# A change to a kernel

A Trainium2 kernel in raw Bass. Each change is traced through the code before it is run; then its result is given, and at the end why.

## The inputs

From the reference program:

~~~python
D_MODEL = 1024
BATCH = 1
SEQ = 256
DEPTH = 1
GLA_HEADS = 4
GLA_DK = D_MODEL // 16
GLA_DV = D_MODEL // 8
GLA_LOWRANK = 16
GLA_TAU = 16.0
GLA_CHUNK = 64
MOBA_HEADS = 4
MOBA_DH = 128
MOBA_BLOCK = 256
MOBA_TOPK = 3
MOBA_QCHUNK = 32
NUM_BUCKETS = 32
MAX_DISTANCE = 128
MAX_EXACT = NUM_BUCKETS // 2
D_FF = 2816
FFN_RES = 0.5
EPS = 1e-6
N_MOD = 9
GLA_QK_W = GLA_HEADS * GLA_DK
GLA_V_W = GLA_HEADS * GLA_DV
MOBA_W = MOBA_HEADS * MOBA_DH
IN_SIZES = (GLA_QK_W, GLA_QK_W, GLA_V_W, GLA_LOWRANK, GLA_V_W, MOBA_W, MOBA_W, MOBA_W, D_MODEL, D_MODEL)
IN_WIDTH = sum(IN_SIZES)
GDN_HEADS = 4
GDN_HEAD_DIM = 128
MLSTM_HEADS = 4
MLSTM_HEAD_DIM = 128
GDN_W = GDN_HEADS * GDN_HEAD_DIM
MLSTM_W = MLSTM_HEADS * MLSTM_HEAD_DIM
CONV_WIDTH = 4
GDN_CHUNK = 64
MLSTM_CHUNK = 64
PROJ_SIZES = (3 * GDN_W, GDN_W, GDN_HEADS, GDN_HEADS,
              2 * MLSTM_W, MLSTM_W, MLSTM_W, MLSTM_HEADS, MLSTM_HEADS)
PROJ_DIM = sum(PROJ_SIZES)
MEM_TOKENS = 256
XA_HEADS = 4
def setup_inputs(seed=0):
    out = dict(first_inputs(seed))
    for name, value in second_inputs(seed + 1).items():
        if name != "x":
            out[name + "_2"] = value
    return out
def setup_inputs(seed=0):
    import zlib
    import numpy as np
    out = dict(_drawn_inputs(seed))
    spreads = {}
    factors = {'b_ada': 4.973,
     'norm_ff1': 5.728,
     'norm_mix': 3.671,
     'b_gla_lr': 7.547,
     'gla_norm': 7.993,
     'rel_bias': 2.795,
     'norm_ff2': 5.901,
     'norm_mix_w_2': 6.364,
     'gdn_norm_w_2': 64.886,
     'mlstm_i_bias_2': 64.0,
     'mlstm_norm_w_2': 200.0,
     'norm_xa_w_2': 37.061,
     'norm_mem_w_2': 31.955,
     'norm_ffn_w_2': 200.0,
     'norm_final_w_2': 183.164}
    for name, (base, spread) in spreads.items():
        noise = np.random.default_rng([zlib.crc32(name.encode()), seed]).standard_normal(out[name].shape)
        drawn = base * np.exp(spread * noise) if base else spread * noise
        out[name] = __import__('jax').numpy.asarray(drawn.astype(out[name].dtype))
    for name, factor in factors.items():
        out[name] = (out[name] * factor).astype(out[name].dtype)
    return out
~~~

## The kernel

This version passes the check below. Parts that the changes do not touch are left out, as marked.

~~~python
import math
from contextlib import ExitStack
import numpy as np
import concourse.bass as bass
from concourse import mybir
F32 = mybir.dt.float32
F32R = mybir.dt.float32r
U32 = mybir.dt.uint32
ALU = mybir.AluOpType
ACT = mybir.ActivationFunctionType
AX = mybir.AxisListType.X
EPS = 1e-6
NEG = -1e30
SLOT = 1024
NRAW = 6
# ... lines 16 to 19 left out
C_SIZE = 640 + 1024 + 128
# ... lines 21 to 42 left out
    def mark(self, ins):
        ins.then_inc(self.sem, 1)
        self.n += 1
        return (self.sem, id(self.sem), self.n)
# ... lines 47 to 52 left out
    def mark(self, ins):
        ins.then_inc(self.sem, 16)
        self.n += 16
        return (self.sem, id(self.sem), self.n)
class Arena:
# ... lines 58 to 60 left out
    def alloc(self, name, n):
        n = (n + 7) // 8 * 8
        assert name not in self.used, name
        self.free_list.sort(key=lambda x: x[0])
        for i in range(len(self.free_list)):
            a0, end, toks, j = self.free_list[i][0], self.free_list[i][0], [], i
            while j < len(self.free_list) and self.free_list[j][0] == end and end - a0 < n:
                end = self.free_list[j][1]
                toks = toks + self.free_list[j][2]
                j += 1
            if end - a0 >= n:
                last = self.free_list[j - 1]
                del self.free_list[i:j]
                if end > a0 + n:
                    self.free_list.append((a0 + n, end, last[2]))
                self.used[name] = (a0, a0 + n)
                return self.t[:, a0:a0 + n], toks
        raise MemoryError(f"{name} {n}: {sorted(self.free_list, key=lambda x: x[0])} {self.used}")
    def free(self, name, *toks):
        a, b = self.used.pop(name)
        self.free_list.append((a, b, [t for t in toks if t is not None]))
class Banks:
    def __init__(self, ps):
        self.ps, self.avail, self.tok = ps, list(range(8)), {}
    def take(self, n=1):
        for i in range(len(self.avail)):
            b = self.avail[i]
            run = [b + k for k in range(n)]
            if all(x in self.avail for x in run):
                for x in run:
                    self.avail.remove(x)
                return b, [self.tok.get(x) for x in run]
# ... lines 93 to 95 left out
    def give(self, b, n, *toks):
        for x in range(b, b + n):
            self.tok[x] = list(toks)
# ... lines 99 to 105 left out
def program(nc, D, out, ctx, tap):
# ... lines 107 to 117 left out
    Ft = sb("Ft", [128, FSIZE])
    ps = ctx.enter_context(nc.psum_tensor("ps", [128, 4096], F32))
    V = Queue(nc.vector, sem("s_v"))
    A = Queue(nc.scalar, sem("s_a"))
    T = Queue(nc.tensor, sem("s_t"))
    P = Queue(nc.gpsimd, sem("s_p"))
    S = Queue(nc.sync, sem("s_s"))
    F = Arena(Ft, FSIZE)
    PB = Banks(ps)
    def load(name, dst, src, q=A, *toks):
        s = DmaSem(sem("d_" + name))
        return s.mark(q(*toks).dma_start(dst, src))
    cst, _ = F.alloc("cst", C_SIZE)
    t_cst = load("cst", cst[:, 0:C_SIZE], D["consts"])
    ident = cst[:, C_ID:C_ID + 128]
# ... lines 133 to 135 left out
    vec, _ = F.alloc("vec", 56)
    vecs = vec.rearrange("p (v k) -> p v k", v=7)
    t_vec = load("vec", vec, D["vecs"])
    cc, _ = F.alloc("cc", 8)
    t_cc = load("cc", cc, D["c"])
    bcol, _ = F.alloc("bcol", 72)
    t_bcol = load("bcol", bcol, D["b_ada_col"])
    bcol9 = bcol.rearrange("p (c k) -> p c k", c=9)
# ... lines 144 to 149 stand in the diff
    def ada(*chunks):
        return [("ada", D["w_ada"][c, k], c, k) for c in chunks for k in range(8)]
    def weave(main, side):
        res, j = [], 0
# ... lines 154 to 187 left out
    cact, _ = F.alloc("cact", 8)
# ... lines 189 to 197 left out
    def free_raw(j, *toks):
        raw_free[j % NRAW] = list(toks)
        freed_raw.add(j)
        pump_loads()
    def prep(j):
        kind = stream[j][0]
        src = raw[:, (j % NRAW) * SLOT:(j % NRAW + 1) * SLOT]
        if kind == "w":
# ... lines 206 to 208 left out
            t1 = A.mark(A(loaded[j], spl_free[p]).activation(hi, src, ACT.Copy))
            t2 = V.mark(V(loaded[j], spl_free[p], t1).tensor_tensor(lo, src, hi.bitcast(F32),
                                                                    ALU.subtract))
            spl_of[j] = (p, hi, lo, [t1, t2])
            free_raw(j, t2)
        elif kind == "ada":
            c, k = stream[j][2:]
            acc = accs[c % 2]
            if k == 0:
                assert c < 2 or c - 2 in ada_done
                t = V.mark(V(loaded[j], t_cact, acc_free[c % 2]).tensor_scalar(
                    acc, src, cact[:, 0:1], None, ALU.mult))
            else:
                t = V.mark(V(loaded[j], ada_tok[c][0]).scalar_tensor_tensor(
                    acc, src, cact[:, k:k + 1], acc, ALU.mult, ALU.add))
            ada_tok[c] = (t, k)
            free_raw(j, t)
        else:
            spl_of[j] = (None, src, None, [loaded[j]])
# ... lines 228 to 248 left out
    def release(slot, tok):
        j, p = slot[0], slot[1]
        if p is None:
            free_raw(j, tok)
        else:
            spl_free[p] = tok
    pump_loads()
    modc, _ = F.alloc("modc", 72)
    modc9 = modc.rearrange("p (c k) -> p c k", c=9)
    gain, _ = F.alloc("gain", 24)
    gain3 = gain.rearrange("p (c k) -> p c k", c=3)
    mod_tok, G, g_tok = {}, {}, {}
    def ada_finish(c):
        acc, ready = accs[c % 2], ada_tok[c][0]
        if c % 3 != 2:
# ... lines 264 to 270 left out
            t = V.mark(V(t, t_bcol).tensor_tensor(modc9[:, c, :], o[:, 0:8], bcol9[:, c, :], ALU.add))
            PB.give(b, 1, t)
            if c % 3 == 1:
                t = V.mark(V(t, t_vec).scalar_tensor_tensor(
                    gain3[:, c // 3, :], modc9[:, c, :], 1.0, vecs[:, (V_FF1, V_MIX, V_FF2)[c // 3], :],
                    ALU.add, ALU.mult))
            mod_tok[c] = t
        else:
            g, w0 = F.alloc(f"G{c // 3}", 1024)
            tb = load(f"bg{c}", g, bc(D["b_ada"][c:c + 1, :], [128, 1024]), P, w0)
# ... lines 281 to 287 left out
            t = V.mark(V(t, tb).tensor_tensor(g, o, g, ALU.add))
            PB.give(b, 2, t)
            if c != 5:
                t = V.mark(V(t).tensor_scalar(g, g, 0.5, None, ALU.mult))
            G[c // 3], g_tok[c // 3] = g, t
        ada_done.add(c)
    def ada_poll():
# ... lines 295 to 323 stand in the diff
        for q in range(4):
            b, w = PB.take()
# ... lines 326 to 334 stand in the diff
            for k in (kk, kk + 1):
                d, oo = u[:, (k - kk) * 256:(k - kk + 1) * 256], o[:, (k - kk) * 256:(k - kk + 1) * 256]
                g1, s1 = gcol[:, k:k + 1], None if scol is None else scol[:, k:k + 1]
                if q % 2:
                    tv = V.mark(V(t, ctok, reads[1]).tensor_scalar(
                        d, oo, g1, s1, ALU.mult, ALU.bypass if s1 is None else ALU.add))
                elif s1 is None:
                    tv = A.mark(A(t, ctok, reads[0]).activation(d, oo, ACT.Copy, scale=g1))
                else:
                    tv = A.mark(A(t, ctok, reads[0]).activation(d, oo, ACT.Identity, scale=g1, bias=s1))
            ta = tv
            PB.give(b, 1, ta, tv)
            ts = split_into(hi[:, q * 512:(q + 1) * 512], lo[:, q * 512:(q + 1) * 512], u, ta, tv, war)
# ... lines 348 to 358 stand in the diff
            a, b = w_hi[:, k * 128:(k + 1) * 128], w_lo[:, k * 128:(k + 1) * 128]
            x, y = x_hi[:, k * 256:(k + 1) * 256], x_lo[:, k * 256:(k + 1) * 256]
            T(wtok, ready[k], war).matmul(o, a, x, start=(k == 0), stop=False)
            T().matmul(o, a, y, start=False, stop=False)
# ... lines 363 to 373 left out
    def proj_col(x_hi, x_lo, ready, evac, n, war=None, after=None):
        for i in range(n):
# ... lines 376 to 380 left out
            if after:
                after()
    def proj_row(x_hi, x_lo, ready, evac, n, after=None):
        for i in range(n):
# ... lines 385 to 387 left out
            for part in range(4):
# ... lines 389 to 393 left out
                if after:
                    after()
# ... lines 396 to 398 left out
        def f(o, t):
            return A.mark(A(t, war).activation(dst, o, ACT.Copy, scale=scale))
        return f
    h_, _ = F.alloc("h", 2048)
# ... lines 403 to 421 stand in the diff
        ap, w = F.alloc(name, n)
        return ap, load(name, ap[:, 0:n], bc(src, [128, n]), P, w)
    mem_kv = {}
    def memory_kv():
# ... lines 426 to 436 left out
        for i in range(2):
            bs = [PB.take() for _ in range(2)]
# ... lines 439 to 448 left out
        mem_kv["tok"] = A.last
    def memory_norm():
        mem_, wm = F.alloc("mem", 2048)
        mem = mem_.rearrange("p (r n) -> p r n", r=2)
        t_mem = load("mem", mem, D["mem"].rearrange("(r p) n -> p r n", p=128), S, wm)
# ... lines 454 to 460 stand in the diff
        while which == 0 and len(ada_done) < 2:
            advance()
            ada_poll()
        ada_poll()
        ready = norm_cols(h, h_tok, gain3[:, g, :], modc9[:, c0, :], [mod_tok[c0], mod_tok[c0 + 1]],
                          name, uhi, ulo, T.last)
        accb, accw = [], []
        for _ in range(4):
# ... lines 469 to 491 left out
        for f in range(22):
# ... lines 493 to 498 left out
            ta = A.mark(A(t, sfree[f % 2]).activation(sg[f % 2][0], o[:, 0:256], ACT.Silu))
            tv = V.mark(V(t, ta, pfree[f % 2]).tensor_tensor(pr[f % 2][0], o[:, 256:512], sg[f % 2][0],
                                                             ALU.mult))
            sfree[f % 2] = tv
            PB.give(b, 1, ta, tv)
            p = f % 4
            hid[f] = split_into(mhi[:, p * 256:(p + 1) * 256], mlo[:, p * 256:(p + 1) * 256],
                                pr[f % 2][0], tv, hfree[p])
# ... lines 507 to 509 left out
            ada_poll()
        down(21)
        m_free = T.last
        ada_poll()
# ... lines 514 to 520 stand in the diff
                PB.give(accb[2 * n + r], 1, tr)
        F.free(f"G{g}", V.last)
        h_tok[0] = toks
# ... lines 524 to 538 stand in the diff
        sq, w = F.alloc("hn_sq" + name, n)
        st, w2 = F.alloc("hn_st" + name, 4 * n_heads)
# ... lines 541 to 550 stand in the diff
        F.free("hn_st" + name, t)
        return t
    def step(gens):
        while gens:
            g = gens.pop(0)
# ... lines 556 to 579 left out
    def make_bias():
# ... lines 581 to 585 left out
        toks = []
# ... lines 587 to 602 left out
        for r, base, off, n in ((0, 255, 0, 128), (1, 127, 128, 256)):
            src = bass.AP(skew.tensor, skew.offset + base, [(2047, 128), (512, 4), (1, n)])
            t2 = s2.mark(A(t, wb).dma_start(b4[:, :, off:off + n], src))
        for off in (0, 256):
            t3 = P.mark(P(t2).affine_select(out=b4[:, :, off:off + 128], in_=b4[:, :, off:off + 128],
# ... lines 608 to 610 left out
    def gla(st):
# ... lines 612 to 624 left out
        ta = A.mark(A(t, w1_).activation(e1, o, ACT.Abs))
        ta = A.mark(A(ta).activation(e1, e1, ACT.Exp, scale=-1.0))
        ta = A.mark(A(ta).activation(e1, e1, ACT.Ln, bias=1.0))
        tv = V.mark(V(t, ta, w).scalar_tensor_tensor(la, o, 0.0, e1, ALU.min, ALU.subtract))
        PB.give(b, 1, tv)
        F.free("e1", tv)
# ... lines 631 to 635 left out
        for d in range(2):
            for r in range(2):
                m = T(tv, t_cst, wb).matmul(o[:, d * 256:(d + 1) * 256], la3[:, r, d * 128:(d + 1) * 128],
# ... lines 639 to 644 left out
        ax_, wx = F.alloc("ax", 512)
        at = at_.rearrange("p (m i) -> p m i", m=8)
        t_at = P.mark(P(w).memset(at_, 0.0))
        yield
        def products(x, y, xt, mask):
# ... lines 650 to 658 left out
            t2 = V.mark(V(t, t_at, t_cst, V.last).copy_predicated(
# ... lines 660 to 664 left out
        _, t_last = products(gq, gk, [st["gq_tok"], st["gk_tok"]], mask8(ident))
# ... lines 666 to 713 left out
        toks = []
# ... lines 715 to 760 left out
    def moba(st):
        mq, mk, mv, b4, bt = st["mq"], st["mk"], st["mv"], st["bias"], st["bias_tok"]
        L_, w = F.alloc("L", 1536)
        L = L_.rearrange("p (h n) -> p h n", h=4)
# ... lines 765 to 783 left out
        for r in range(2):
            for hh in range(4):
                c = slice(128, 384) if r else slice(0, 128)
                k = r * 4 + hh
                ta = A.mark(A(t).activation(L[:, hh, c], L[:, hh, c], ACT.Exp, bias=sm[:, k:k + 1],
                                            accum_out=sm[:, 8 + k:9 + k]))
        t = V.mark(V(ta).reciprocal(sm[:, 16:24], sm[:, 8:16]))
        t1 = V.mark(V(t).tensor_tensor(L[:, :, 0:128], L[:, :, 0:128],
                                       bc(sm[:, 16:20].unsqueeze(2), [128, 4, 128]), ALU.mult))
        t2 = V.mark(V(t).tensor_tensor(L[:, :, 128:384], L[:, :, 128:384],
# ... lines 794 to 829 left out
    wlr, _ = F.alloc("wlr", 256)
    wlr_tok = load("wlr", wlr[0:16, :], D["w_gla_lr"])
    bgl, _ = F.alloc("bgl", 256)
# ... lines 833 to 836 left out
    def block1_mix():
        st = {}
        ada_poll()
        ready = norm_cols(h, h_tok[0], gain3[:, 1, :], modc9[:, 3, :], [mod_tok[3], mod_tok[4]],
                          "mix", uhi, ulo, T.last)
# ... lines 842 to 848 left out
        for r in range(2):
            m = T(t, t_cst, wb).transpose(o[0:16, r * 128:(r + 1) * 128], gr[:, r * 16:r * 16 + 16], ident)
# ... lines 851 to 855 left out
        gq, _, wq = view("gq", 2, 256)
        gk, _, wk = view("gk", 2, 256)
# ... lines 858 to 864 left out
        _, st["gv"], wv = view("gv", 2, 512)
# ... lines 866 to 873 left out
        for nm in ("mq", "mk"):
            _, st[nm], w = view(nm, 4, 256)
# ... lines 876 to 878 left out
            proj_col(uhi, ulo, ready, evm, 4, after=tick)
        _, st["mv"], wm_ = view("mv", 2, 512)
# ... lines 881 to 883 left out
        proj_row(uhi, ulo, ready, evmv, 1, after=tick)
        gens.append(moba(st))
        gog, gog3, w = view("gog", 2, 512)
        gn, tg = row_bc("gn", 128, D["gla_norm"])
# ... lines 888 to 891 left out
        proj_row(uhi, ulo, ready, evg, 1, after=tick)
        st["gog"], st["gog_raw"], st["gn"], st["gn_tok"] = gog, gg, gn, tg
# ... lines 894 to 899 left out
        proj_col(uhi, ulo, ready, evs, 16, after=tick)
# ... lines 901 to 908 left out
        free = [[wp, wg], [wp, wg]]
        mready, war = [], T.last
        for n in range(8):
# ... lines 912 to 914 left out
            for src, sl, c, rt in ((st["oaT"], sa, 0, st["oaT_tok"]), (st["obT"], sm_, 256, st["obT_tok"])):
                for k in range(4):
                    a = sl[2][:, (n % 2) * 512 + k * 128:(n % 2) * 512 + k * 128 + 128]
                    m = T(sl[4], rt, wb).matmul(PB.ap(b)[:, c:c + 256], a, src[:, k * 256:(k + 1) * 256],
# ... lines 919 to 924 left out
            tv = V.mark(V(half, t1, free[n % 2]).tensor_tensor(
# ... lines 926 to 928 left out
            tm = V.mark(V(tv).tensor_tensor(mrg[:, y:y + 256], pr[:, x:x + 256], pr[:, x + 256:x + 512],
                                            ALU.add))
            ts = split_into(mhi[:, n * 256:(n + 1) * 256], mlo[:, n * 256:(n + 1) * 256],
                            mrg[:, y:y + 256], tm, war)
            PB.give(b, 1, tv)
            free[n % 2] = ts
            mready.append(ts)
        F.free("sg", V.last)
        for nm in ("pr", "mrg"):
            F.free(nm, free[0], free[1])
# ... lines 939 to 945 stand in the diff
    def stage_cols(src, toks, name, hi, lo, war):
        ready = []
        uf, wu = F.alloc("uf_" + name, 1024)
        reads = [wu, wu]
        for q in range(4):
            b, w = PB.take()
            o = PB.ap(b)
            for k in range(2):
                for r in range(2):
                    m = T(w, toks, t_cst).transpose(
                        o[:, k * 256 + r * 128:k * 256 + r * 128 + 128],
                        src[:, r, (2 * q + k) * 128:(2 * q + k) * 128 + 128], ident)
            t = T.mark(m)
            u = uf[:, (q % 2) * 512:(q % 2) * 512 + 512]
            ta = A.mark(A(t, reads[q % 2]).activation(u, o, ACT.Copy))
            PB.give(b, 1, ta)
            ts = split_into(hi[:, q * 512:(q + 1) * 512], lo[:, q * 512:(q + 1) * 512], u, ta, war)
# ... lines 963 to 966 left out
    def scalars16(st, ready):
        b16, w = F.alloc("b16", 24)
        t0 = P.mark(P(w).memset(b16, 0.0))
        s = DmaSem(sem("d_b16"))
        for c, nm in ((0, "gdn_dt_bias_2"), (8, "mlstm_i_bias_2"), (12, "mlstm_f_bias_2"),
                      (16, "gdn_a_log_2")):
            tb = s.mark(P(t0).dma_start(b16[:, c:c + 4], bc(D[nm], [128, 4])))
# ... lines 974 to 979 left out
        t = V.mark(V(t, tb, w).tensor_tensor(X, o[:, 0:32].rearrange("p (r c) -> p r c", r=2),
                                             bc(b16[:, 0:16].unsqueeze(1), [128, 2, 16]), ALU.add))
        PB.give(b, 1, t)
        ta = A.mark(A(t, w2).activation(ln_, X_, ACT.Abs))
        ta = A.mark(A(ta).activation(ln_, ln_, ACT.Exp, scale=-1.0))
        te = A.mark(A(tb).activation(b16[:, 20:24], b16[:, 16:20], ACT.Exp))
        ta = A.mark(A(ta).activation(ln_, ln_, ACT.Ln, bias=1.0))
# ... lines 987 to 990 left out
        t1 = V.mark(V(ta, t, w3).scalar_tensor_tensor(la, x4(0), 0.0, l4(0), ALU.max, ALU.add))
        t1 = V.mark(V(t1, te).scalar_tensor_tensor(la, la, -1.0, bc(b16[:, 20:24].unsqueeze(2),
                                                                    [128, 4, 2]), ALU.mult, ALU.mult))
        t2 = V.mark(V(t).tensor_copy(li, x4(8)))
        t3 = V.mark(V(ta).scalar_tensor_tensor(lf, x4(12), 0.0, l4(12), ALU.min, ALU.subtract))
# ... lines 996 to 999 left out
        st.update(la=la, beta=beta, li=li, lf=lf, la_tok=t1, beta_tok=t4, li_tok=t2, lf_tok=t3,
# ... lines 1001 to 1006 left out
        T(t1, t_cst, wb).matmul(o[:, 0:8], causal, sc_[:, 0:8], start=True, stop=True)
# ... lines 1008 to 1014 left out
        tg = V.mark(V(t).tensor_copy(gc, g))
        t5 = V.mark(V(t, tg).tensor_tensor(kd, gl, gc, ALU.subtract))
        t6 = V.mark(V(t, w).tensor_copy(bm, bb.rearrange("p r h -> p h r")))
        PB.give(b, 1, t6)
        ta = A.mark(A(tg).activation(be, gc, ACT.Exp))
        tkd = A.mark(A(t5).activation(kd, kd, ACT.Exp))
        tbe = V.mark(V(ta, t4).tensor_tensor(be, be, beta, ALU.mult))
        tsj = V.mark(V(t6, t2).tensor_tensor(sj, li, bm, ALU.subtract))
        st.update(gc=gc, be=be, kd=kd, sj=sj, bm=bm, gc_tok=tg, be_tok=tbe, kd_tok=tkd, sj_tok=tsj,
                  bm_tok=t6)
    def conv_evac(tiles, dst, wt, wt_tok, wd, toks):
# ... lines 1026 to 1029 left out
        def f(i, o, t):
            p, c, q = pads[i % 2][0], cv[i % 2][0], tiles[i]
            t0 = A.mark(A(t, state_["pad"][i % 2]).activation(p[:, 3:259], o, ACT.Copy))
            tc = V.mark(V(t0, wt_tok, state_["cv"][i % 2]).tensor_scalar(
                c, p[:, 3:259], wt[:, q * 4 + 3:q * 4 + 4], None, ALU.mult))
            for k in (2, 1, 0):
                tc = V.mark(V(tc).scalar_tensor_tensor(c, p[:, k:k + 256], wt[:, q * 4 + k:q * 4 + k + 1],
                                                       c, ALU.mult, ALU.add))
            state_["pad"][i % 2] = tc
            ts = A.mark(A(tc, wd).activation(dst(i), c, ACT.Silu))
            state_["cv"][i % 2] = ts
            toks.append(ts)
            return t0
# ... lines 1043 to 1047 left out
    def bcast8(col8, tok, rhs, rtok):
        b, wb = PB.take(2)
        o = PB.ap(b, 2)
        for m_ in range(8):
            c = bc(col8[:, m_:m_ + 1], [128, 128])
            m = T(tok, rtok, wb).matmul(o[:, m_ * 128:(m_ + 1) * 128], c, rhs, start=True, stop=True)
# ... lines 1054 to 1059 left out
    def gdn(st):
        x, toks = st["gx"], st["gx_tok"]
        sc = st["sc"]
        sq, w = F.alloc("sq", 2048)
        t = A.mark(A(toks, w).activation(sq, x[:, 0:2048], ACT.Square))
# ... lines 1065 to 1067 left out
            m = T(t, t_ones, wb).matmul(o[:, m_:m_ + 1], sq[:, m_ * 128:(m_ + 1) * 128], onescol,
                                        start=True, stop=True)
        t = T.mark(m)
        F.free("sq", t)
# ... lines 1072 to 1079 stand in the diff
        for i in range(2):
            b, o, t = bcast8(rn[:, 32 + 8 * i:40 + 8 * i], tv, ident, t_cst)
            xs = x[:, i * 1024:(i + 1) * 1024]
            t = V.mark(V(t).tensor_tensor(xs, xs, o, ALU.mult))
            PB.give(b, 2, t)
            tn.append(t)
        F.free("rn", T.last)
# ... lines 1087 to 1089 left out
        b, o, t = bcast8(sc[:, 8:16], st["beta_tok"], ident, t_cst)
        tk = V.mark(V(t, tn[1], w).tensor_tensor(kb_, x[:, 1024:2048], o, ALU.mult))
        PB.give(b, 2, tk)
        yield
        b, o, t = bcast8(sc[:, 0:8], st["la_tok"], causal, t_cst)
        DT, w = F.alloc("DT", 1024)
        tv = V.mark(V(t, st["gc_tok"], w).tensor_tensor(m3(DT), m3(o), b8(sc[:, 32:40]), ALU.subtract))
        qd, w = F.alloc("qd", 512)
        eg = m3(o)[:, 1::2, :]
        tq = A.mark(A(t, tv, w).activation(qd.rearrange("p (h i) -> p h i", h=4), eg, ACT.Exp))
        PB.give(b, 2, tv, tq)
        tv = V.mark(V(tv).tensor_scalar(DT, DT, 0.0, None, ALU.min))
        td = A.mark(A(tv).activation(DT, DT, ACT.Exp))
        tq = V.mark(V(tq, tn[0]).tensor_tensor(qd.rearrange("p (h i) -> p h i", h=4),
# ... lines 1104 to 1109 left out
        for dst, ww, rhs, rt, mask in ((at, w, kb, tk, levels[:, 7, :]), (qk, w2, q, tn[0], causal)):
# ... lines 1111 to 1116 left out
            t = V.mark(V(t, td, ww).tensor_tensor(dst, o, DT, ALU.mult))
# ... lines 1118 to 1128 left out
        t0 = P.mark(P(w1_, t_cst).tensor_copy(m3(tm), mask8f(ident)))
        t1 = P.mark(P(w2_, t_cst).tensor_copy(m3(tt), mask8f(ident)))
        ttok = [[t0, t1], [t0, t1]]
        alfree = [al[0][1], al[1][1]]
        yfree = [wy, wy]
        for n, lv in enumerate(range(6, -1, -1)):
            a = al[n % 2][0]
            ta = P.mark(P(t_at, alfree[n % 2]).tensor_tensor(m3(a), m3(at), mask8f(levels[:, lv, :]),
                                                             ALU.mult))
            ty = []
            for hf in range(2):
                b, wb = PB.take()
                for j in range(4):
                    c = slice((hf * 4 + j) * 128, (hf * 4 + j + 1) * 128)
                    m = T(ta, ttok[hf], wb).matmul(PB.ap(b)[:, j * 128:(j + 1) * 128], a[:, c], tm[:, c],
# ... lines 1144 to 1150 left out
            for hf in range(2):
                new = []
                for which in range(2):
                    if which == 0 and lv == 0:
                        continue
                    b, wb = PB.take()
                    for j in range(4):
                        c = slice((hf * 4 + j) * 128, (hf * 4 + j + 1) * 128)
                        lhs, rhs = (tt[:, c], y[:, c]) if which == 0 else (y[:, c], tt[:, c])
# ... lines 1160 to 1162 left out
                    new.append((which, b, t))
                yfree[hf] = T.last
                res = []
                for which, b, t in new:
                    d = (tm, tt)[which][:, hf * 512:(hf + 1) * 512]
                    t2 = V.mark(V(t, new[-1][2], ttok[hf]).tensor_tensor(d, d, PB.ap(b), ALU.subtract))
                    PB.give(b, 1, t2)
                    res.append(t2)
                ttok[hf] = res
            yield
        for nm in ("gat", "al0", "al1", "gy", "tm"):
            F.free(nm, T.last, V.last, P.last)
# ... lines 1175 to 1179 left out
        for m_ in range(8):
            m = T(tn[1], wb).transpose(o[:, m_ * 128:(m_ + 1) * 128], k[:, m_, :], ident)
# ... lines 1182 to 1257 left out
    def mlstm(st):
        x, toks, mv, mvt = st["mx"], st["mx_tok"], st["mlv"], st["mlv_tok"]
# ... lines 1260 to 1274 left out
        E = E_.rearrange("p (h n) -> p h n", h=4)
# ... lines 1276 to 1288 left out
        for hh in range(4):
# ... lines 1290 to 1294 left out
            t2 = V.mark(V(tq, t).scalar_tensor_tensor(E[:, hh, :], o[:, 0:384], 128.0 ** -0.5,
# ... lines 1296 to 1300 left out
        bd, wd = PB.take()
        od = PB.ap(bd)
        bn = []
        for r in range(2):
            b, wb = PB.take()
            o = PB.ap(b)
            for hh in range(4):
# ... lines 1308 to 1313 left out
                for n, (l, j) in enumerate(parts):
                    m = T(wd, t_ones).matmul(od[:, r * 4 + hh:r * 4 + hh + 1], l, onescol,
# ... lines 1316 to 1328 left out
        t1 = V.mark(V(t, st["bm_tok"], w).tensor_tensor(r4(dn[:, 0:8]), r4(od[:, 8:16]), st["bm"],
                                                        ALU.add))
        ta = A.mark(A(t1).activation(dn[:, 8:16], dn[:, 0:8], ACT.Exp, scale=-1.0))
        t2 = A.mark(A(t, t1).activation(dn[:, 16:24], od[:, 0:8], ACT.Abs))
        PB.give(bd, 1, t2)
        t2 = V.mark(V(t2, ta).tensor_tensor(dn[:, 16:24], dn[:, 16:24], dn[:, 8:16], ALU.max))
        t2 = V.mark(V(t2).reciprocal(dn[:, 24:32], dn[:, 16:24]))
        mo, w = F.alloc("mh", 1024)
        res = []
        for r in range(2):
            b, tb = bn[r]
            tr = V.mark(V(t2, tb, w).tensor_tensor(
# ... lines 1341 to 1346 left out
    def block2_mix():
        st = {}
        wt, w = F.alloc("convw", 80)
        wt_tok = load("convw", wt, D["conv_w"], P, w)
        gn, tgn = row_bc("gdnn", 128, D["gdn_norm_w_2"])
        mn, tmn = row_bc("mln", 512, D["mlstm_norm_w_2"])
        ready = norm_cols(h, h_tok[0], vecs[:, V_MIX2, :], None, t_vec, "mix2", uhi, ulo, T.last)
# ... lines 1354 to 1372 left out
        proj_row(uhi, ulo, ready, evz, 1, after=tick)
# ... lines 1374 to 1378 left out
        proj_col(uhi, ulo, ready, f, 8, after=tick)
        done()
        F.free("convw", V.last)
        _, mlv, w3 = view("mlv", 2, 512)
# ... lines 1383 to 1387 left out
        proj_row(uhi, ulo, ready, evv, 1, after=tick)
# ... lines 1389 to 1394 left out
        proj_row(uhi, ulo, ready, evo, 1, after=tick)
        F.free("mln", *mg)
        gens.append(mlstm(st))
        for _ in memory_kv():
# ... lines 1399 to 1404 left out
        mix = mix_.rearrange("p (r n) -> p r n", r=2)
        go3 = st["go"].rearrange("p (r n) -> p r n", r=2)
        mh3 = st["mh"].rearrange("p (r n) -> p r n", r=2)
        toks = []
        for r in range(2):
            toks.append(head_norm(go3[:, r, :], st["go_tok"], 4, gz3[:, r, :], gg, mix[:, r, 0:512], w,
                                  f"a{r}"))
            toks.append(head_norm(mh3[:, r, :], st["mh_tok"], 4, mo3[:, r, :], mg, mix[:, r, 512:1024], w,
                                  f"b{r}"))
        for nm in ("go", "mh", "gz", "mo", "sc16", "bm16"):
# ... lines 1415 to 1421 stand in the diff
        ready = norm_cols(h, h_tok[0], vecs[:, V_XA, :], None, t_vec, "xa", uhi, ulo, T.last)
        kT, vR = mem_kv["k"], mem_kv["v"]
        q_, q, w = view("xq", 8, 256)
        tq = []
# ... lines 1426 to 1437 left out
        def scores(hh):
            b, wb = PB.take()
            o = PB.ap(b)
            for r in range(2):
                for d in range(2):
                    m = T(tq[2 * hh + d], mem_kv["tok"], wb).matmul(
# ... lines 1444 to 1450 left out
            for r in range(2):
                ta = A.mark(A(t1, wp).activation(p[:, hh, r, :], o3[:, r, :], ACT.Exp,
                                                 bias=sm[:, c + r:c + r + 1], scale=1.0 / 16.0,
                                                 accum_out=sm[:, 8 + c + r:9 + c + r]))
            PB.give(b, 1, ta)
            t2 = V.mark(V(ta).reciprocal(sm[:, 16 + c:18 + c], sm[:, 8 + c:10 + c]))
            hs[hh] = V.mark(V(t2).tensor_tensor(p[:, hh], p[:, hh],
                                                bc(sm[:, 16 + c:18 + c].unsqueeze(2), [128, 2, 256]),
                                                ALU.mult))
        def values(hh):
            b, wb = PB.take()
            o = PB.ap(b)
            for mm in range(2):
                for r in range(2):
                    m = T(hs[hh], wb).transpose(o[:, mm * 256 + r * 128:mm * 256 + r * 128 + 128],
                                                p[:, hh, r, mm * 128:(mm + 1) * 128], ident)
            t = T.mark(m)
            t = A.mark(A(t, wpt).activation(pt[:, hh].rearrange("p m i -> p (m i)"), o, ACT.Copy))
            PB.give(b, 1, t)
            b, wb = PB.take()
            o = PB.ap(b)
            for d in range(2):
                for mm in range(2):
                    m = T(t, wb).matmul(o[:, d * 256:(d + 1) * 256],
                                        vR[:, mm, hh * 256 + d * 128:hh * 256 + d * 128 + 128],
                                        pt[:, hh, mm, :], start=(mm == 0), stop=(mm == 1))
            t = T.mark(m)
            t = A.mark(A(t, wo_, hs.get("o")).activation(otmp, PB.ap(b), ACT.Copy))
            PB.give(b, 1, t)
            ts = split_into(mhi[:, hh * 512:(hh + 1) * 512], mlo[:, hh * 512:(hh + 1) * 512], otmp, t, war)
            hs["o"] = ts
            oready[2 * hh] = oready[2 * hh + 1] = ts
        for n in range(4):
# ... lines 1484 to 1490 left out
            if n:
                values(n - 1)
        values(3)
        for nm in ("xq", "xp", "xpt", "xsm"):
            F.free(nm, T.last, V.last)
# ... lines 1496 to 1502 stand in the diff
        NG = 12
        gw, tgw = row_bc("ffn_row", 1024, D["norm_ffn_w_row"])
        sk, w = F.alloc("subk", 2048)
        t_sk = load("subk", sk, D["sub_keys"], P, w)
        io, w = F.alloc("iota16", 16)
# ... lines 1508 to 1517 stand in the diff
            accb.append(PB.take())
        gb = [F.alloc(f"gb{i}", 1024) for i in range(NG)]
        gsem = [DmaSem(sem(f"gb{i}")) for i in range(NG)]
# ... lines 1521 to 1538 left out
        junk, jw = F.alloc("pjunk", 1024)
# ... lines 1540 to 1546 left out
        def top16(src, spare, val, idx, war_v, war_i, tok):
            t = V.mark(V(tok, war_v).max(val[:, 0:8], src))
            t = V.mark(V(t, war_i).max_index(idx[:, 0:8], val[:, 0:8], src))
            t = V.mark(V(t).match_replace(spare, val[:, 0:8], src, -3.0e38))
            t = V.mark(V(t).max(val[:, 8:16], spare))
            return V.mark(V(t).max_index(idx[:, 8:16], val[:, 8:16], spare))
        def route(hh):
# ... lines 1554 to 1581 left out
            t = V.mark(V(t1, fr["cand"]).tensor_tensor(
                c4, bc(tv4[:, 0].unsqueeze(3), [128, 2, 16, 16]),
                bc(tv4[:, 1].unsqueeze(2), [128, 2, 16, 16]), ALU.add))
# ... lines 1585 to 1601 left out
            for half in range(2):
# ... lines 1603 to 1606 left out
                t1 = V.mark(V(t, fr["wk"], t_io).tensor_tensor(
                    w2, bc(pf.unsqueeze(2), [128, 32, 16]), bc(io.unsqueeze(1), [128, 32, 16]),
                    ALU.is_equal))
                t1 = V.mark(V(t1).tensor_tensor(w4, w4, bc(nf.unsqueeze(2), [128, 2, 16, 16]), ALU.mult))
                res.append(V.mark(V(t1).tensor_reduce(pf, w2, AX, ALU.add)))
                yield
            fr["wk"] = res
            t = V.mark(V(res).scalar_tensor_tensor(ixf[:, 0:32], ixf[:, 0:32], 128.0, ixf[:, 32:64],
                                                   ALU.mult, ALU.add))
# ... lines 1616 to 1623 left out
            for r in range(2):
                t1 = A.mark(A(t, gtw).activation(g3[:, r, :], b3[:, r, :], ACT.Exp, bias=ng[:, r:r + 1],
                                                 accum_out=sm[:, 2 + r:3 + r]))
            fr["best"] = t1
            t1 = V.mark(V(t1).reciprocal(sm[:, 4:6], sm[:, 2:4]))
            t1 = V.mark(V(t1).tensor_tensor(g3, g3, bc(sm[:, 4:6].unsqueeze(2), [128, 2, 16]), ALU.mult))
            fr["sm"] = t1
            gate_tok[hh] = t1
        def gather(table, r, hh, s):
# ... lines 1633 to 1635 left out
            t = gsem[i].mark(P(id_tok[hh], gfree[i]).indirect_dma_start(
# ... lines 1637 to 1639 left out
        def use_v(hh, r, s, i, t):
# ... lines 1641 to 1643 left out
            td = A.mark(A(dot_tok[hh], dgfree[k], t_cst).activation(dg[k][0], ident, ACT.Copy,
                                                                    scale=wgt[:, c:c + 1]))
            first, last = hh == 0 and s == 0, hh == 7 and s == 15
            for n in range(2):
                b, wb = accb[r * 2 + n]
                m = T(td, t, wb).matmul(PB.ap(b), dg[k][0], gb[i][0][:, n * 512:(n + 1) * 512],
                                        start=first, stop=last)
            dgfree[k] = gfree[i] = T.mark(m)
        def use_u(hh, r, s, i, t):
            c = hh * 32 + r * 16 + s
            gfree[i] = V.mark(V(t, t_row, dw, jw, V.last).tensor_tensor_reduce(
                junk, gb[i][0], xn[:, r, :], 1.0, 0.0, ALU.mult, ALU.add, dots[:, c:c + 1]))
            return gfree[i]
        slots = [(r, s) for s in range(16) for r in range(2)]
        for _ in route(0):
            pass
        for hh in range(9):
            gen = route(hh + 1) if hh < 7 else None
            for n, (r, s) in enumerate(slots):
                if hh < 8:
                    i, t = gather("peer_u_2", r, hh, s)
                    td = use_u(hh, r, s, i, t)
# ... lines 1666 to 1670 left out
            if gen:
                for _ in gen:
                    pass
            if hh < 8:
                c = slice(hh * 32, (hh + 1) * 32)
                ta = A.mark(A(td, wgw).activation(wgt[:, c], dots[:, c], ACT.Gelu))
                dot_tok[hh] = V.mark(V(ta, gate_tok[hh]).tensor_tensor(wgt[:, c], wgt[:, c],
                                                                       gates[:, c], ALU.mult))
        toks = []
        for r in range(2):
            for n in range(2):
                hv = h[:, r, n * 512:(n + 1) * 512]
                b, _ = accb[r * 2 + n]
                t = V.mark(V(T.last, h_tok[0]).tensor_tensor(hv, hv, PB.ap(b), ALU.add))
                PB.give(b, 1, t)
                toks.append(t)
# ... lines 1687 to 1700 stand in the diff
    cross_attention()
    tapf("x3", h, h_tok[0])
    peer()
    final_rows("norm_final_w_2")
    so = DmaSem(sem("s_out"))
    t = so.mark(S(h_tok[0]).dma_start(out.rearrange("(r p) n -> p r n", p=128), h))
# ... lines 1707 to 1742 left out
def layout(x):
# ... lines 1744 to 1754 left out
    d = {
# ... lines 1756 to 1775 left out
        "norm_final": x["norm_final"][None], "norm_final_w_2": x["norm_final_w_2"][None],
# ... lines 1777 to 1792 left out
def kernel(**inputs):
# ... lines 1794 to 1797 left out
    D = {k: nc.dram_tensor(k, a.shape, F32, kind="ExternalInput").ap() for k, a in arrays.items()}
    D["skew"] = nc.dram_tensor("skew", [128, 2048], F32, kind="Internal").ap()
# ... lines 1800 to 1803 left out
~~~

## The check

Each version is built for the chip and then run in the instruction-level simulator with its race detector on. The run must end, and the outputs must be finite and agree with the reference within bounds. A version can fail by a data race, a semaphore race, a deadlock, NaN or inf, wrong values, a read of memory that it has not written, or a refusal by the build. The simulator fills memory that was never written with NaN and refuses most reads of bytes that still belong to an earlier tile.

## Change 1, to the kernel above

~~~diff
--- before.py
+++ after.py
@@ -144,6 +144,8 @@
     ones, _ = F.alloc("ones", 128)
     t_ones = V.mark(V().memset(ones, 1.0))
     onescol = ones[:, 0:1]
+    mhalf, _ = F.alloc("mhalf", 16)
+    t_mhalf = P.mark(P().memset(mhalf, -0.5))
     stream = []
     def weights(name, n, kind="w", a=0):
         return [(kind, D[name][i]) for i in range(a, a + n)]
@@ -295,29 +297,36 @@
         for c in range(9):
             if c not in ada_done and ada_tok.get(c, (0, 0))[1] == 7:
                 ada_finish(c)
-    def rms(src, name, n, eps_tok):
-        st, w = F.alloc("rs_" + name, 8)
-        junk, wj = F.alloc("junk_" + name, 2 * n)
-        jv = junk.rearrange("p (r n) -> p r n", r=2)
-        t0 = A.mark(A(eps_tok, w, wj).activation(jv[:, 0, :], src[:, 0, :], ACT.Square,
-                                                 accum_out=st[:, 0:1]))
-        t1 = V.mark(V(eps_tok, w, wj).tensor_tensor_reduce(jv[:, 1, :], src[:, 1, :], src[:, 1, :], 1.0,
-                                                           0.0, ALU.mult, ALU.add, st[:, 1:2]))
-        t = V.mark(V(t0, t1).tensor_scalar(st[:, 2:4], st[:, 0:2], 1.0 / n, EPS, ALU.mult, ALU.add))
-        t = A.mark(A(t).activation(st[:, 4:6], st[:, 2:4], ACT.Sqrt))
-        t = V.mark(V(t).reciprocal(st[:, 6:8], st[:, 4:6]))
-        return st[:, 6:8], t, junk
+    squares = {}
+    def square(name, i, src, tok):
+        if name not in squares:
+            st, w = F.alloc("rs_" + name, 8)
+            junk, wj = F.alloc("junk_" + name, 512)
+            squares[name] = (st, junk, w, wj, {})
+        st, junk, w, wj, toks = squares[name]
+        toks[i] = A.mark(A(tok, w, wj, *toks.values()).activation(junk, src, ACT.Square, accum_out=st[:, i:i + 1]))
+        return toks[i]
+    def rms(src, name, src_tok):
+        for r in range(2):
+            for n in range(2):
+                if name not in squares or 2 * r + n not in squares[name][4]:
+                    square(name, 2 * r + n, src[:, r, n * 512:(n + 1) * 512], src_tok)
+        st, junk, _, _, toks = squares.pop(name)
+        F.free("junk_" + name, *toks.values())
+        t = V.mark(V(*toks.values()).tensor_tensor(st[:, 4:6], st[:, 0:4:2], st[:, 1:4:2], ALU.add))
+        t = V.mark(V(t).tensor_scalar(st[:, 4:6], st[:, 4:6], 1.0 / 1024, EPS, ALU.mult, ALU.add))
+        t = P.mark(P(t, t_mhalf).tensor_tensor(st[:, 6:8], st[:, 4:6], mhalf[:, 0:2], ALU.pow))
+        return st[:, 6:8], t
     def split_into(hi, lo, src, *toks):
         t1 = A.mark(A(*toks).activation(hi, src, ACT.Copy))
         t2 = V.mark(V(t1, *toks).tensor_tensor(lo, src, hi.bitcast(F32), ALU.subtract))
         return [t1, t2]
     def norm_cols(src, src_tok, gcol, scol, ctok, name, hi, lo, war, want_row=None):
-        rs, t, junk = rms(src, name, 1024, src_tok)
-        xn = junk.rearrange("p (r n) -> p r n", r=2)
-        tx = []
-        for r in range(2):
-            tx.append(V.mark(V(t).tensor_scalar(xn[:, r, :], src[:, r, :], rs[:, r:r + 1], None,
-                                                ALU.mult)))
+        rs, t = rms(src, name, src_tok)
+        dgr_, wd = F.alloc("dgr_" + name, 256)
+        dgr = dgr_.rearrange("p (r n) -> p r n", r=2)
+        td = [V.mark(V(t, wd, t_cst).tensor_scalar(dgr[:, r, :], ident, rs[:, r:r + 1], None, ALU.mult))
+              for r in range(2)]
         uf, wu = F.alloc("uf_" + name, 1024)
         ready = []
         reads = [wu, wu]
@@ -326,9 +335,10 @@
             o = PB.ap(b)
             for k in range(2):
                 for r in range(2):
-                    m = T(w, tx[r], t_cst).transpose(
+                    m = T(w, td[r], src_tok).matmul(
                         o[:, k * 256 + r * 128:k * 256 + r * 128 + 128],
-                        xn[:, r, (2 * q + k) * 128:(2 * q + k) * 128 + 128], ident)
+                        src[:, r, (2 * q + k) * 128:(2 * q + k) * 128 + 128], dgr[:, r, :],
+                        start=True, stop=True)
             t = T.mark(m)
             u = uf[:, (q % 2) * 512:(q % 2) * 512 + 512]
             kk = 2 * q
@@ -348,11 +358,10 @@
             reads[q % 2] = ts
             ready += [ts, ts]
         F.free("uf_" + name, *reads[0], *reads[1])
-        if want_row is None:
-            F.free("junk_" + name, T.last)
-            F.free("rs_" + name, *tx)
-        else:
-            want_row(xn, tx)
+        F.free("dgr_" + name, T.last)
+        F.free("rs_" + name, V.last)
+        if want_row is not None:
+            want_row(rs, t)
         return ready
     def col_tile(o, w_hi, w_lo, x_hi, x_lo, ready, wtok, nk=8, war=None):
         for k in range(nk):
@@ -403,19 +412,21 @@
     h = h_.rearrange("p (r n) -> p r n", r=2)
     t_h = load("x", h, D["x"].rearrange("(r p) n -> p r n", p=128))
     h_tok = [t_h]
-    def residual(g, gtok):
+    def residual(g, gtok, norm):
         toks = []
         def f(i, r, o, t):
             hv = h[:, r, i * 512:(i + 1) * 512]
             if g is None:
                 t = V.mark(V(t, h_tok[0]).tensor_tensor(hv, o, hv, ALU.add))
                 toks.append(t)
+                square(norm, 2 * r + i, hv, t)
                 return t
             tmp, w = F.alloc("restmp", 512)
             t1 = V.mark(V(t, gtok, w).tensor_tensor(tmp, o, g[:, i * 512:(i + 1) * 512], ALU.mult))
             t2 = V.mark(V(t1, h_tok[0]).tensor_tensor(hv, hv, tmp, ALU.add))
             F.free("restmp", t2)
             toks.append(t2)
+            square(norm, 2 * r + i, hv, t2)
             return t1
         return f, toks
     def row_bc(name, n, src):
@@ -454,7 +465,7 @@
         mem_kv["ready"] = norm_cols(mem, t_mem, vecs[:, V_MEM, :], None, t_vec, "mem", mhi, mlo, T.last)
         F.free("mem", A.last, V.last)
     m_free = None
-    def ffn(which, name):
+    def ffn(which, name, after):
         nonlocal m_free
         g = which
         c0 = 3 * which
@@ -514,7 +525,7 @@
         for i in range(2):
             F.free(f"sg{i}", sfree[i])
             F.free(f"pr{i}", *pfree[i])
-        f, toks = residual(G[g], g_tok[g])
+        f, toks = residual(G[g], g_tok[g], after)
         for n in range(2):
             for r in range(2):
                 tr = f(n, r, PB.ap(accb[2 * n + r]), T.last)
@@ -524,15 +535,19 @@
     def tapf(name, ap, toks):
         if tap:
             tap(name, ap, S, toks)
-    def final_rows(name):
+    def final_rows(name, after=None):
         g, tg = row_bc("g_" + name, 1024, D[name])
-        rs, t, junk = rms(h, name, 1024, h_tok[0])
+        rs, t = rms(h, name, h_tok[0])
         toks = []
-        for r in range(2):
-            toks.append(V.mark(V(t, tg).scalar_tensor_tensor(h[:, r, :], h[:, r, :], rs[:, r:r + 1], g,
-                                                             ALU.mult, ALU.mult)))
-        for n in ("g_" + name, "rs_" + name, "junk_" + name):
-            F.free(n, *toks)
+        for n in range(2):
+            for r in range(2):
+                hv = h[:, r, n * 512:(n + 1) * 512]
+                toks.append(V.mark(V(t, tg).scalar_tensor_tensor(
+                    hv, hv, rs[:, r:r + 1], g[:, n * 512:(n + 1) * 512], ALU.mult, ALU.mult)))
+                if after:
+                    square(after, 2 * r + n, hv, toks[-1])
+        F.free("g_" + name, *toks)
+        F.free("rs_" + name, *toks)
         h_tok[0] = toks
     def head_norm(o, otok, n_heads, gate, gtok, dst, war, name):
         n = n_heads * 128
@@ -541,10 +556,9 @@
         v3 = lambda x: x.rearrange("p (h d) -> p h d", d=128)
         t = V.mark(V(otok, w).tensor_tensor(sq, o, o, ALU.mult))
         t = V.mark(V(t, w2).tensor_reduce(st[:, 0:n_heads], v3(sq), AX, ALU.add))
-        a, b, c = (st[:, k * n_heads:(k + 1) * n_heads] for k in (1, 2, 3))
+        a, c = (st[:, k * n_heads:(k + 1) * n_heads] for k in (1, 2))
         t = V.mark(V(t).tensor_scalar(a, st[:, 0:n_heads], 1.0 / 128, EPS, ALU.mult, ALU.add))
-        t = A.mark(A(t).activation(b, a, ACT.Sqrt))
-        t = V.mark(V(t).reciprocal(c, b))
+        t = P.mark(P(t, t_mhalf).tensor_tensor(c, a, mhalf[:, 0:n_heads], ALU.pow))
         t = V.mark(V(t).tensor_tensor(v3(sq), v3(o), bc(c.unsqueeze(2), [128, n_heads, 128]), ALU.mult))
         t = V.mark(V(t, gtok, war).tensor_tensor(dst, sq, gate, ALU.mult))
         F.free("hn_sq" + name, t)
@@ -939,7 +953,7 @@
         F.free("oaT", T.last)
         F.free("obT", T.last)
         ada_poll()
-        f, toks = residual(G[1], g_tok[1])
+        f, toks = residual(G[1], g_tok[1], "ff2")
         proj_row(mhi, mlo, mready, f, 2)
         F.free("G1", V.last)
         h_tok[0] = toks
@@ -1072,8 +1086,7 @@
         rn, w = F.alloc("rn", 48)
         tv = V.mark(V(t, w).tensor_scalar(rn[:, 0:16], o[:, 0:16], EPS, None, ALU.add))
         PB.give(b, 1, tv)
-        ta = A.mark(A(tv).activation(rn[:, 16:32], rn[:, 0:16], ACT.Sqrt))
-        tv = V.mark(V(ta).reciprocal(rn[:, 32:48], rn[:, 16:32]))
+        tv = P.mark(P(tv, t_mhalf).tensor_tensor(rn[:, 32:48], rn[:, 0:16], mhalf, ALU.pow))
         tv = V.mark(V(tv).tensor_scalar(rn[:, 32:40], rn[:, 32:40], 128.0 ** -0.5, None, ALU.mult))
         yield
         tn = []
@@ -1415,7 +1428,7 @@
             F.free(nm, *toks)
         mready = stage_cols(mix, toks, "mixed", mhi, mlo, T.last)
         F.free("mixed", T.last)
-        f, tk = residual(None, None)
+        f, tk = residual(None, None, "xa")
         proj_row(mhi, mlo, mready, f, 2)
         h_tok[0] = tk
     def cross_attention():
@@ -1496,7 +1509,7 @@
         F.free("xo", hs["o"])
         F.free("kT", T.last)
         F.free("vR", T.last)
-        f, tk = residual(None, None)
+        f, tk = residual(None, None, "ffn")
         proj_row(mhi, mlo, oready, f, 2)
         h_tok[0] = tk
     def peer():
@@ -1508,10 +1521,11 @@
         t_io = load("iota16", io, D["iota16"], P, w)
         hold = {}
         ready = norm_cols(h, h_tok[0], vecs[:, V_FFN, :], None, t_vec, "ffn", uhi, ulo, T.last,
-                          want_row=lambda xn, tx: hold.update(xn=xn, tx=tx))
-        xn = hold["xn"]
-        t_row = [V.mark(V(T.last, tgw, hold["tx"]).tensor_tensor(xn[:, r, :], xn[:, r, :], gw, ALU.mult))
-                 for r in range(2)]
+                          want_row=lambda rs, t: hold.update(rs=rs, t=t))
+        xn_, wx = F.alloc("xn", 2048)
+        xn = xn_.rearrange("p (r n) -> p r n", r=2)
+        t_row = [V.mark(V(wx, tgw, hold["t"]).scalar_tensor_tensor(
+            xn[:, r, :], h[:, r, :], hold["rs"][:, r:r + 1], gw, ALU.mult, ALU.mult)) for r in range(2)]
         F.free("ffn_row", *t_row)
         accb = []
         for _ in range(4):
@@ -1687,14 +1701,14 @@
         for i in range(NG):
             F.free(f"gb{i}", gfree[i])
         h_tok[0] = toks
-    ffn(0, "ff1")
+    ffn(0, "ff1", "mix")
     tapf("h1", h, h_tok[0])
     block1_mix()
     tapf("h2", h, h_tok[0])
-    ffn(2, "ff2")
+    ffn(2, "ff2", "norm_final")
     for i in range(2):
         F.free(f"acc{i}", acc_free[i])
-    final_rows("norm_final")
+    final_rows("norm_final", "mix2")
     tapf("x1", h, h_tok[0])
     block2_mix()
     tapf("x2", h, h_tok[0])
~~~

### Trace

**Step 1, the hunks in order.**
- 144: `mhalf`, 16 columns, filled with -0.5 by P (`t_mhalf`).
- 295: `rms` is rebuilt. `square` makes four A Square passes into `st[:, 0:4]` with a 512-column junk tile. V sums them and P raises the result to -0.5. `norm_cols` builds `dgr` (256 columns) instead of a normalised copy.
- 326: the transposes of `xn` become matmuls of `src` against `dgr`.
- 348: frees `dgr_` and `rs_`; `want_row(rs, t)` comes after them.
- 403: `residual` gains `norm` and issues squares.
- 454, 514: `ffn` gains `after`.
- 524: `final_rows` works in four pieces and can issue squares.
- 541: `head_norm` uses the P pow.
- 939, 1415, 1496: names "ff2", "xa" and "ffn".
- 1072: `rn` by pow.
- 1508: `peer` allocates `xn` itself and reads `h` and `rs`.
- 1687: names passed to `ffn` and `final_rows`.

**Step 2, `mhalf`.** P writes all 16 columns. The readers are `mhalf[:, 0:2]`, `mhalf[:, 0:n_heads]` with 4 or 8, and all 16 for `rn[:, 32:48]`. Each carries `t_mhalf`. The shapes agree: [128,2], [128,4], [128,8] and [128,16]. Every operand is SBUF, so GpSimd never touches PSUM; in `gdn`, V first moves `o` to `rn[:, 0:16]`. The Trainium skill does not say whether `pow` is legal in a GpSimd tensor_tensor, so that stays a residual risk. The bases are a mean square plus 1e-6 or a sum plus EPS, hence positive, and no NaN arises there.

**Step 3, the square index.** `residual` calls `square(norm, 2 * r + i, hv, t)` with `hv = h[:, r, i*512:...]`. Then (r,i) = (0,0), (0,1), (1,0), (1,1) give columns 0, 1, 2, 3. `rms` adds `st[:, 0:4:2]` = columns 0, 2 to `st[:, 1:4:2]` = columns 1, 3. Row block 0 gets 0+1 and row block 1 gets 2+3, then 1/1024 is applied. The values are right, and each column is written before V reads it, by `V(*toks.values())`.

**Step 4, names.** Can an old sum be consumed by the wrong norm? `ffn(0,...,"mix")` feeds `norm_cols(...,"mix")`. Block 1 feeds "ff2", used by `ffn(2,"ff2",...)`. That one feeds "norm_final", used by `final_rows("norm_final","mix2")`, which feeds "mix2". Block 2 feeds "xa" and cross attention feeds "ffn". The names "ff1", "mem" and "norm_final_w_2" find no entry and compute all four inside `rms`. Every later write of h lies after the named norm, so no sum is stale.

**Step 5, junk reuse on ScalarE.** Four writes hit the same 512 columns. The second waits on `*toks.values()`, holding the first; the fourth waits on three. Both `w` and `wj` are waited on. The junk free carries all four tokens. This is ordered.

**Step 6, h under in-place writers.** In `final_rows`, could V overwrite h while A still squares the "norm_final" slices? `V(t, tg)` waits on P's token, which waits on V, which waits on all four squares. The pieces then write disjoint slices, and `square(after, ..., toks[-1])` waits for its own piece. In block 2 the next write of h waits on a T token from `proj_row`; that T work consumes tiles derived from dgr, hence from rs and the squares. The same chain covers "xa", "ffn" and "mix".

**Step 7, T now reads h.** Writers of h after each norm wait on a later T token. MATMULs complete in program order by the Trainium skill's TensorE page, so the earlier reads of h are finished. `ffn` passes `T.last` to `f`. In `peer`, the final add waits on `T.last`.

**Step 8, the `mem` tile.** `F.free("mem", A.last, V.last)` names no T token although T now reads `mem`. Is a reload of those bytes unordered against T? At q = 3 the evacuation waits on `t = T.mark(m)`, and `split_into` on A and V waits on that evacuation. A.last and V.last therefore both imply that the last matmul has finished, and with it the earlier ones.

**Step 9, the matmul itself.** out[f, tok] = sum over p of src[p, f] * dgr[p, tok], and dgr is diagonal with rs. The result is src[tok, f] * rs[tok], what the transpose of xn gave. Both operands are F32, 128 by 128. Four regions of 128 columns fill one bank. Each `start=True` clears the bits of the bank, but no region accumulates across two matmuls, so clearing harms nothing. The off-diagonal products are zero times finite h. `td[r]` waits on `t`, `wd` and `t_cst`; `src_tok` is waited on by T. `dgr_` is freed with T.last, the q = 3 mark.

**Step 10, `rs` after its free.** `F.free("rs_" + name, V.last)` precedes `want_row(rs, t)`, and `peer` then allocates `xn` and reads `rs[:, r:r+1]`. Can xn cover rs? `rs_ffn` was placed by first fit in the lowest hole, start a, size S, during the residual of cross attention, and junk (512) by the same rule.
- If S ≥ 1544: junk sits at a+8..a+520 and `ffn_row` (1024) at a+520..a+1544, still held. The hole holding rs is 520 long, too short for 2048.
- If S < 1544: the hole is shorter than 2048 and bounded by used tiles; no printed free between the two points enlarges it.

So xn misses rs.

**Step 11, the next owner of rs.** Its free token predates `t_row`. In the first case `gb0` (1024) takes a..a+1024. It coalesces over `ffn_row`, whose tokens are `*t_row`, and its gathers wait on `id_tok[hh]`, presumably from V's routing, whose forming lines are left out. In the other cases a small later tile could land on rs. The lines allocating those are partly left out; the printed writers on A (`dg`, `wgt`, `g3`, `sm`) wait on V results issued after `t_row`. No printed unordered writer appears.

**Step 12, `xn`.** It is written whole by two V instructions that wait on `wx`, `tgw` and T's q = 3 mark; the value h * rs * gw equals the old one. `use_u` waits on `t_row`.

**Step 13, remaining places.** `head_norm` uses columns 4:8 and 8:12 of 16 with 4 heads, and 8:16 and 16:24 of 32 with 8, V to P to V, each waited on. `rn` columns 16:32 are now neither written nor read in printed lines. Every new wait names an instruction already issued, so no cycle forms. FSIZE is not printed. The junk tile shrinks from 2048 to 512 but now lives across `proj_row` in residuals, so first-fit fragmentation is an open but modest build risk.

**Step 14, weighing.** No certain fault was found. The riskiest access is the read of `rs` after its free; it closes on `ffn_row` being held until `F.free("ffn_row", *t_row)`. What remains is the legality of pow on GpSimd and arena fit, both build refusals. The forecast is that the version should pass.

Verdict before the run: it passes the check (chance of passing: 80 in 100).

### Result

The version passed the check.

## Why change 1 passed

A near version failed with a data race:

~~~text
RaceCondition: Single-core race (core 0)
READ(Ft) without proper synchronization with prior op WRITE(Ft) which is Pool instruction #5, but this READ is only synchronized with Pool instructions through #4.
Prior Instruction I-54 :  PL Memset out=[dt.float32@Ft_set+2056:[[29952, 128], [1, 16]]] mode=Const constant=3204448256  update:S[s_p]++1
Current Instruction I-184 :  PL TensorTensor wait:S[s_v]>=22 out=[dt.float32@Ft_set+6790:[[29952, 128], [1, 2]]] in=[dt.float32@Ft_set+6788:[[29952, 128], [1, 2]], dt.float32@Ft_set+2056:[[29952, 128], [1, 2]]] op=AluOpType.pow  update:S[s_p]++1
~~~

From that version to this one:

~~~diff
--- before.py
+++ after.py
@@ -146,5 +146,5 @@
     onescol = ones[:, 0:1]
     mhalf, _ = F.alloc("mhalf", 16)
-    P.mark(P().memset(mhalf, -0.5))
+    t_mhalf = P.mark(P().memset(mhalf, -0.5))
     stream = []
     def weights(name, n, kind="w", a=0):
@@ -316,5 +316,5 @@
         t = V.mark(V(*toks.values()).tensor_tensor(st[:, 4:6], st[:, 0:4:2], st[:, 1:4:2], ALU.add))
         t = V.mark(V(t).tensor_scalar(st[:, 4:6], st[:, 4:6], 1.0 / 1024, EPS, ALU.mult, ALU.add))
-        t = P.mark(P(t).tensor_tensor(st[:, 6:8], st[:, 4:6], mhalf[:, 0:2], ALU.pow))
+        t = P.mark(P(t, t_mhalf).tensor_tensor(st[:, 6:8], st[:, 4:6], mhalf[:, 0:2], ALU.pow))
         return st[:, 6:8], t
     def split_into(hi, lo, src, *toks):
@@ -559,5 +559,5 @@
         a, c = (st[:, k * n_heads:(k + 1) * n_heads] for k in (1, 2))
         t = V.mark(V(t).tensor_scalar(a, st[:, 0:n_heads], 1.0 / 128, EPS, ALU.mult, ALU.add))
-        t = P.mark(P(t).tensor_tensor(c, a, mhalf[:, 0:n_heads], ALU.pow))
+        t = P.mark(P(t, t_mhalf).tensor_tensor(c, a, mhalf[:, 0:n_heads], ALU.pow))
         t = V.mark(V(t).tensor_tensor(v3(sq), v3(o), bc(c.unsqueeze(2), [128, n_heads, 128]), ALU.mult))
         t = V.mark(V(t, gtok, war).tensor_tensor(dst, sq, gate, ALU.mult))
@@ -1087,5 +1087,5 @@
         tv = V.mark(V(t, w).tensor_scalar(rn[:, 0:16], o[:, 0:16], EPS, None, ALU.add))
         PB.give(b, 1, tv)
-        tv = P.mark(P(tv).tensor_tensor(rn[:, 32:48], rn[:, 0:16], mhalf, ALU.pow))
+        tv = P.mark(P(tv, t_mhalf).tensor_tensor(rn[:, 32:48], rn[:, 0:16], mhalf, ALU.pow))
         tv = V.mark(V(tv).tensor_scalar(rn[:, 32:40], rn[:, 32:40], 128.0 ** -0.5, None, ALU.mult))
         yield
~~~

The easiest place to break is P reading its own constant. `t_mhalf = P.mark(P().memset(mhalf, -0.5))` writes 16 columns, and here every pow names that mark: `P(t, t_mhalf)` in `rms` and `head_norm`, `P(tv, t_mhalf)` in `gdn`.

The near version dropped the token in all three. Its message names the pair. I-54 is the Memset at Ft+2056, and I-184 is the TensorTensor that reads [1, 2] there, with only `S[s_v]>=22` as its wait. That V value implied Pool work through #4, while the memset is #5. The [1, 2] width fits the pow in `rms`. The message supports the rule: a read on the Pool queue needs a wait or an explicit drain covering the earlier write on it.

The GPSIMD page says consecutive Pool instructions are no barrier between cores, for partitions that a different core wrote. Both operands here span 128 partitions, so each core would read what it wrote itself. That page therefore names no chip hazard for the near version. Not run on a chip.

The other risk is `rs` read in `peer` after `F.free("rs_" + name, V.last)`. `F.free("ffn_row", *t_row)` comes after both `xn` writes, but whether it keeps `xn` off `rs` depends on the arena layout.

The trace in hindsight. Step 2 decided it with "Each carries `t_mhalf`", though it did not ask what happens if P reads behind its own memset without that wait, and step 14 ranked another access as riskiest.

Step 10 rests on a guess about the free holes, and step 11 on left-out lines ("presumably from V's routing"). The pass settles, for the simulator, the doubts about pow on GpSimd, arena fit, and `rs` after its free. How pow on GpSimd and the read of `rs` after its free behave on the chip is not settled.

To carry over. When a change adds a constant that an engine writes and the same engine later reads, check that every reader is behind a wait or an explicit drain that covers the write, as a wait on the write's own token does; waits on another engine may cover only earlier instructions of that queue.
